# A change to a kernel

A Trainium2 kernel in Tile for eight cores. Each change is traced through the code before it is run; then its result is given, and at the end why.

## The inputs

From the reference program:

~~~python
D_MODEL = 1024
BATCH = 1
SEQ = 512
DEPTH = 1
S5_WIDTH = 512
S5_GROUP = 16
S5_GROUPS = S5_WIDTH // S5_GROUP
S5_STATE = 64
S5_DT_MIN = 1e-3
S5_DT_MAX = 1e-1
DA_HEADS = 4
DA_HEAD_DIM = 64
DA_V_DIM = 2 * DA_HEAD_DIM
DA_QK_WIDTH = DA_HEADS * 2 * DA_HEAD_DIM
DA_V_WIDTH = DA_HEADS * DA_V_DIM
DA_SUBLN_EPS = 1e-5
Q_BLOCK = 128
RW_HEAD = 64
RW_WIDTH = 512
RW_HEADS = RW_WIDTH // RW_HEAD
RW_DECAY_LORA = 32
RW_A_LORA = 32
RW_V_LORA = 32
RW_G_LORA = 96
RW_LN_EPS = 64e-5
RW_SHIFT_WIDTH = 3 * RW_WIDTH + RW_DECAY_LORA + RW_A_LORA + RW_G_LORA
N_BRANCH = 3
BRANCH_WIDTH = 512
IN_S5_END = S5_WIDTH
IN_Q_END = IN_S5_END + DA_QK_WIDTH
IN_K_END = IN_Q_END + DA_QK_WIDTH
IN_V_END = IN_K_END + DA_V_WIDTH
IN_RW_END = IN_V_END + RW_SHIFT_WIDTH
N_IN = IN_RW_END + N_BRANCH * D_MODEL
RW_R_END = RW_WIDTH
RW_K_END = 2 * RW_WIDTH
RW_V_END = 3 * RW_WIDTH
RW_W_END = RW_V_END + RW_DECAY_LORA
RW_A_END = RW_W_END + RW_A_LORA
NORM_EPS = 1e-6
~~~

The reference program's inputs, by name, type and shape, before any split over the cores:

~~~text
x: bfloat16 [1, 512, 1024]
norm1_g: bfloat16 [1, 1024]
w_in: bfloat16 [1, 1024, 6816]
s5_lambda_re: bfloat16 [1, 32, 64]
s5_lambda_im: bfloat16 [1, 32, 64]
s5_log_dt: bfloat16 [1, 32]
s5_b_re: bfloat16 [1, 32, 64, 16]
s5_b_im: bfloat16 [1, 32, 64, 16]
s5_c_re: bfloat16 [1, 32, 16, 64]
s5_c_im: bfloat16 [1, 32, 16, 64]
s5_d: bfloat16 [1, 512]
s5_w_glu: bfloat16 [1, 512, 512]
da_q_gain: bfloat16 [1, 2, 64]
da_k_gain: bfloat16 [1, 2, 64]
da_lambda: bfloat16 [1, 4, 64]
da_subln_g: bfloat16 [1, 128]
rw_mu: bfloat16 [1, 1696]
rw_w0: bfloat16 [1, 512]
rw_w2: bfloat16 [1, 32, 512]
rw_a0: bfloat16 [1, 512]
rw_a2: bfloat16 [1, 32, 512]
rw_g2: bfloat16 [1, 96, 512]
rw_k_k: bfloat16 [1, 512]
rw_k_a: bfloat16 [1, 512]
rw_r_k: bfloat16 [1, 8, 64]
rw_ln_g: bfloat16 [1, 512]
rw_ln_b: bfloat16 [1, 512]
rw_v0: bfloat16 [0, 512]
rw_v1: bfloat16 [0, 512, 32]
rw_v2: bfloat16 [0, 32, 512]
w_branch: bfloat16 [1, 3, 512, 1024]
w_out: bfloat16 [1, 1024, 1024]
norm2_g: bfloat16 [1, 1024]
w_ffn_in: bfloat16 [1, 1024, 5632]
w_ffn_out: bfloat16 [1, 2816, 1024]
~~~

## The kernel

This version passes the check below. Parts that the changes do not touch are left out, as marked.

~~~python
import contextlib
import itertools
import math
import re
import numpy as np
import ml_dtypes
import concourse.bass as bass
from concourse import mybir
BF = mybir.dt.bfloat16
F = mybir.dt.float32
I32 = mybir.dt.int32
AF = mybir.ActivationFunctionType
ALU = mybir.AluOpType
AX = mybir.AxisListType
A8 = ("core_a", "core_b", "hbm")
GROUPS = [list(range(8))]
def input_shard_spec():
    return {
        "s5_lambda_re": (None, A8, None),
        "s5_lambda_im": (None, A8, None),
        "s5_log_dt": (None, A8),
        "s5_b_re": (None, A8, None, None),
# ... lines 23 to 39 left out
def _consts():
    i = np.arange(128)[:, None]
    j = np.arange(128)[None, :]
    same = (i // 64) == (j // 64)
    cols = {}
    cols["ident"] = (i == j)
    cols["blk"] = same
    cols["blkc"] = (i == j) - same / 64.0
    cols["mean128"] = np.full((128, 1), 1 / 128.0)
    cols["pair"] = (i % 64) == (j % 64)
    up = same & (i < j)
    upi = same & (i <= j)
    cols["mask4"] = np.concatenate([up, upi, up, upi], 1)
    for s in (1, 2, 4, 8, 16, 32):
        m = ((i // (2 * s)) == (j // (2 * s))) & ((i // s) % 2 == 1) & ((j // s) % 2 == 0)
        cols["low%d" % s] = m
    cols["up1"] = cols["low1"].T
    cols["blk2"] = (i // 64) == np.arange(2)[None, :]
    rst = np.ones((128, 256))
    rst[:, ::64] = 0.0
    cols["rst"] = rst
    off = {}
    ii = np.arange(128)[:, None]
    for n_ in ("E1",):
        e1 = np.zeros((128, 4, 240))
        for g in range(4):
            for c in range(16):
                e1[16 * g + c, g, 112 + c] = 1
        cols["E1"] = e1.reshape(128, -1)
    rr = np.zeros((128, 8, 112))
    for t in range(8):
        for c in range(16):
            rr[16 * t + c, t, 48 + c] = 1
    cols["RR"] = rr.reshape(128, -1)
    cols["J"] = (ii % 16 == j % 16) & (ii // 16 == 7 - j // 16)
    cols["nv"] = np.broadcast_to(np.concatenate([np.arange(9), 8 * np.arange(1, 65)])[None, :], (128, 73))
    mats = []
    n = 0
    for k, v in cols.items():
        v = np.asarray(v, np.float32)
        off[k] = (n, v.shape[1])
        n += v.shape[1]
        mats.append(v)
    tab = np.concatenate(mats, 1).astype(ml_dtypes.bfloat16)
    kk = np.arange(256)[None, :]
    qi = np.arange(128)[:, None]
    lo_t = np.where(kk <= qi, 0.0, -1e30)
    hi_t = np.where(kk <= 128 + qi, 0.0, -1e30)
    one, zero = np.ones((128, 1)), np.zeros((128, 1))
    am = np.stack([np.concatenate(v, 1) for v in ((lo_t, hi_t, one, zero), (hi_t, lo_t, zero, one))], 0).astype(ml_dtypes.bfloat16)
    return tab, off, am
_ORDER = (
    "R42WR4B5RBRBRB2RB2RBRBR3BRBR6BRBR3BR3BR5B4RBR25WR8BARBRARBR2AR2AR2AR3AWA2B3ARAR3AWA13B4ABAR2BR2ABABARBABABRAB2"
    "RBAB2RB2A10RBAR4ARARBARAR2ABR3BRBARARBRABRABRA33RBAR2AB2A10B10R3B5ARB3RBAB2R2WARABRB2AB3A21RA5RA4WAR3A2RARARAR"
    "B3RB3A2B4RBWB26ABAR4B5AB2RB9R2ARBAWARA2B6RB7AB3R2ABA5R4BR4B15RB9RBRBRB2R12BRARBR5BR7B2R4BRBABRB3ABR7B8RAR4ABAR"
    "BR7BR5BA3RA2BR7ABAR5B3AB24RB11R7B27R2B2R3BABRBA4R3ABR4B2ABR5BRBAR7B9AR5BRBAR7BR6BR11BR5BR27BR5BR6BR5BR2BR4B3RB"
    "R2BRABAR2BRAB2R3BA3R2ABRAR5A3RBR4BRBRBRBRBRBRBRBRBR3BA7B5ARB2A5BAB25A5R2"
)
def _merge(streams, order):
    for key, n in re.findall(r"([A-Z])(\d*)", order):
        for _ in range(int(n or 1)):
            next(streams[key], None)
    for g in streams.values():
        for _ in g:
            pass
def kernel(tc, ins, outs):
    nc = tc.nc
    V, S, PE, P = nc.vector, nc.scalar, nc.tensor, nc.gpsimd
    SP = nc.sync
    tab, off, am = _consts()
    tab_d = nc.inline_tensor(tab, name="ctab")
    am_d = nc.inline_tensor(am, name="amask")
    with (
        tc.sbuf_pool(name="c", bufs=1) as cp,
        tc.sbuf_pool(name="w", bufs=2) as wp,
        tc.psum_pool(name="psr", bufs=4) as pr_,
        tc.psum_pool(name="psb", bufs=1) as pb_,
        tc.psum_pool(name="psa", bufs=3) as pa_,
        contextlib.ExitStack() as es,
    ):
        def T(shape, dt=BF, name=None, tag=None):
            return cp.tile(shape, dt, name=name, tag=tag or name)
        def PS(shape, dt=F):
            return pr_.tile(shape, dt, name="ps", tag="ps")
        def PB(shape, dt=F):
            return pb_.tile(shape, dt, name="pb", tag="pb")
        def PA(shape, dt=F):
            return pa_.tile(shape, dt, name="pa", tag="pa")
        ncol = tab.shape[1]
        ct = T([128, ncol], BF, "ct")
        def C(name, n=None):
            o, w = off[name]
            return ct[:, o:o + (n or w)]
        ctr = itertools.count()
        def rsq(y, x):
            t = T([128, 8], F, "nt%d" % next(ctr))
            n = x.shape[1]
            V.tensor_scalar(out=y.bitcast(I32), in0=x.bitcast(I32), scalar1=-0.5, scalar2=float(0x5F3759DF), op0=ALU.mult, op1=ALU.add)
            yield
            for _ in range(2):
                V.tensor_tensor(out=t[:, 0:n], in0=y, in1=y, op=ALU.mult)
                yield
                V.scalar_tensor_tensor(out=t[:, 0:n], in0=t[:, 0:n], scalar=-0.5, in1=x, op0=ALU.mult, op1=ALU.mult)
                yield
                V.scalar_tensor_tensor(out=y, in0=t[:, 0:n], scalar=1.5, in1=y, op0=ALU.add, op1=ALU.mult)
                yield
        def now(gen):
            for _ in gen:
                pass
        xs = []
        xin = ins["x"][0].rearrange("(t p) d -> t p d", p=128)
        for t in range(4):
            x_t = T([128, 1024], BF, "x%d" % t)
            (SP if t < 2 else S).dma_start(out=x_t[:], in_=xin[t])
            xs.append(x_t)
        S.dma_start(out=ct[:, 0:128], in_=tab_d[:, 0:128])
        pid_pe = PE.partition_id()
        pid = SP.partition_id()
        prg = T([8, 128], BF, "prg")
        S.dma_start(out=prg[:], in_=ins["norm1_g"][0].rearrange("(k p) -> k p", p=128))
# ... lines 160 to 162 left out
        S.dma_start(out=ct[:, off["nv"][0]:], in_=tab_d[:, off["nv"][0]:])
        ldt = T([128, 4], BF, "ldt")
        P.dma_start(out=ldt[:], in_=ins["s5_log_dt"][0:1, :].to_broadcast([128, 4]))
        P.dma_start(out=prB[0:2, :], in_=ins["s5_lambda_re"][0].rearrange("(s g) p -> s (g p)", s=2))
        P.dma_start(out=prB[2:4, :], in_=ins["s5_lambda_im"][0].rearrange("(s g) p -> s (g p)", s=2))
# ... lines 168 to 171 left out
        RW = 2048
        def loadw(name, start, n):
            t_ = T([128, 8, n], BF, name)
            SP.dma_start(out=t_[:], in_=wi[:, :, bass.ds(start, n)] if not isinstance(start, int) else wi[:, :, start:start + n])
            return t_
# ... lines 177 to 181 left out
        xT = T([128, 8, 514], BF, "xT")
        rsB = T([128, 514], F, "rsB")
        Bz = T([128, 2, 2, 240], BF, "Bz")
        Bp = T([128, 4, 2, 64], BF, "Bp")
        Kp = T([128, 4, 2, 64], BF, "Kp")
# ... lines 187 to 189 left out
        def row2(eng, tile_, r, ap):
            eng.dma_start(out=tile_[r:r + 1, :].rearrange("o (d c) -> o d c", d=2), in_=ap.unsqueeze(1).to_broadcast([1, 2, 64]))
        def setrow(tile_, names):
            for i, n in enumerate(names):
                prow[n] = (tile_, i)
# ... lines 195 to 200 left out
        wlo = loadw("wlo", RW + 1536, 160)
        wk = loadw("wk", RW + 512 + pid * 64, 64)
        wr = loadw("wr", RW + pid * 64, 64)
        wv = loadw("wv", RW + 1024 + pid * 64, 64)
        SP.dma_start(out=ct[:, 128:off["E1"][0]], in_=tab_d[:, 128:off["E1"][0]])
# ... lines 206 to 212 left out
        P.dma_start(out=prA[4:5, 0:96], in_=mu[0:1, 1600:1696])
# ... lines 214 to 217 left out
        P.dma_start(out=g2w[:], in_=ins["rw_g2"][0])
# ... lines 219 to 221 left out
        SP.dma_start(out=br_[:], in_=ins["s5_b_re"][0].rearrange("(s g) p c -> (g p) s c", s=2))
        SP.dma_start(out=bi_[:], in_=ins["s5_b_im"][0].rearrange("(s g) p c -> (g p) s c", s=2))
# ... lines 224 to 227 left out
        SP.dma_start(out=ct[:, off["E1"][0]:off["nv"][0]], in_=tab_d[:, off["E1"][0]:off["nv"][0]])
        wkk = loadw("wkk", 1024 + head * 128, 128)
        wq = loadw("wq", 512 + head * 128, 128)
        wvv = loadw("wvv", 1536 + head * 128, 128)
        amk = T([128, 514], BF, "amk")
        SP.dma_start(out=amk[:], in_=am_d[bass.ds(par, 1), :, :].rearrange("o p k -> p (o k)"))
        SP.dma_start(out=prC[0:1, :], in_=ins["da_q_gain"][0:1].rearrange("o a b -> o (a b)"))
        SP.dma_start(out=prC[1:2, :], in_=ins["da_k_gain"][0:1].rearrange("o a b -> o (a b)"))
        SP.dma_start(out=prC[2:3, :], in_=ins["da_subln_g"][0:1, :])
        SP.dma_start(out=prC[3:7, :].rearrange("g (q c) -> g q c", q=8), in_=ins["s5_d"][0].rearrange("(g c) -> g c", g=4).unsqueeze(1).to_broadcast([4, 8, 16]))
        lvB = T([128, 4, 64], BF, "lvB")
        SP.dma_start(out=lvB[:].rearrange("p a b -> p (a b)"), in_=ins["da_lambda"].rearrange("o a b -> o (a b)").to_broadcast([128, 256]))
        wglu = T([128, 8, 64], BF, "wglu")
        wbA = T([128, 8, 128], BF, "wbA")
        wbB = T([128, 4, 128], BF, "wbB")
        wbC = T([128, 8, 128], BF, "wbC")
        for h in range(2):
            SP.dma_start(out=wglu[64 * h:64 * h + 64], in_=ins["s5_w_glu"][0].rearrange("(r c) m -> c r m", c=64))
        wg = [loadw("wg%d" % n, 3744 + n * 1024 + pid * 128, 128) for n in range(3)]
        for h in range(2):
            SP.dma_start(out=wbA[64 * h:64 * h + 64], in_=ins["w_branch"][0, 0].rearrange("(r c) m -> c r m", c=64))
            SP.dma_start(out=wbC[64 * h:64 * h + 64], in_=ins["w_branch"][0, 2].rearrange("(r c) m -> c r m", c=64))
        SP.dma_start(out=wbB[:], in_=ins["w_branch"][0, 1].rearrange("(r c) m -> c r m", c=128))
        wo = T([128, 8, 1024], BF, "wo")
        SP.dma_start(out=wo[:], in_=ins["w_out"][0].rearrange("(r c) m -> c r m", c=128))
        xr = T([128, 512], BF, "xr")
        g2B = T([128, 512], BF, "g2B")
        for h in range(2):
            SP.dma_start(out=xr[64 * h:64 * h + 64, :], in_=ins["x"][0, bass.ds(pid * 64, 64), 512 * h:512 * h + 512])
            SP.dma_start(out=g2B[64 * h:64 * h + 64, :], in_=ins["norm2_g"][0:1, 512 * h:512 * h + 512].to_broadcast([64, 512]))
        wfg = T([128, 8, 352], BF, "wfg")
        wfu = T([128, 8, 352], BF, "wfu")
        wfi = ins["w_ffn_in"][0].rearrange("(k p) c -> p k c", p=128)
        SP.dma_start(out=wfg[:], in_=wfi[:, :, bass.ds(pid * 352, 352)])
        SP.dma_start(out=wfu[:], in_=wfi[:, :, bass.ds(pid * 352 + 2816, 352)])
        yga, yaa, yba, yca = (T([128, 8, 256], BF, n) for n in ("yga", "yaa", "yba", "yca"))
        ma = T([128, 8, 64], BF, "ma")
        AG = "R p f -> S p R f"
        def bcast(cc, i, dst, src, **kw):
            n = cc.remote_dma_broadcast_einops(dst, src, remote_sem=cc.sems[i], **kw)
            cc.wait_inc(cc.sems[i], n, acquire=[dst])
        cc1 = es.enter_context(tc.collective(replica_groups=GROUPS, shared_outs=[yga[:], yaa[:], yba[:], yca[:], ma[:]], sems=5))
        ident = C("ident")
        V.memset(kc[:], 0.0)
        S.activation(kc[:, 7:8], kc[:, 6:7], AF.Exp)
        idf = T([128, 128], F, "idf")
        P.tensor_copy(idf[:], ident)
        prf = T([128, 128], F, "prf")
        g1c = T([128, 8], F, "g1c")
        ss = T([128, 4], F, "ss")
        mse = T([128, 4], F, "mse")
        rs1 = T([128, 4], F, "rs1")
        pgc = PS([128, 8], BF)
        PE.transpose(pgc[:], prg[:], ident[0:8, 0:8])
        V.tensor_copy(g1c[:], pgc[:])
        def bcol(dst, col_):
            PE.matmul(dst, col_.to_broadcast([128, 128]), idf[:], start=True, stop=True)
        def gfold(eng, w_ap, n):
            eng.tensor_tensor(out=w_ap, in0=w_ap, in1=g1c[:].unsqueeze(2).to_broadcast([128, 8, n]), op=ALU.mult)
        pcs = {}
        def col(name):
            t_, r = prow[name]
            return pcs[t_][:, r:r + 1]
        def pcol(nm, t_, ps):
            pp = ps([128, 32], BF)
            PE.transpose(pp[:], t_[:], ident[0:32, 0:32])
            pc = T([128, 32], F, "pc" + nm)
            V.tensor_copy(pc[:], pp[:])
            pcs[nm] = pc
            return pc
        def bcol2(dst, c2):
            for c in range(2):
                PE.matmul(dst[64 * c:64 * c + 64], c2[:, c:c + 1].to_broadcast([128, 64]), idf[:], start=True, stop=True)
        whl = T([128, 4, 8, 128], BF, "whl")
        gt = T([128, 3, 512], BF, "gt")
        pcd = T([128, 16], F, "pcd")
        pcA_d = T([128, 16], F, "pcA_d")
        def proj_fold(w, m0, m):
            z = PS([128, 257])
            for k in range(8):
                for h in range(2):
                    PE.matmul(z[64 * h:64 * h + 64, :], w[:, k, m0:m0 + m], xT[:, k, 1 + 256 * h:258 + 256 * h], start=k == 0, stop=k == 7)
                    yield
            return z
        def shift(z, mi, out, h, p=128, sfx=""):
            zs = T([128, 257], F, "zs" + sfx)
            if h is None:
                V.tensor_tensor(out=zs[:], in0=z[:], in1=rsF[:], op=ALU.mult)
                yield
            else:
                V.tensor_tensor(out=zs[0:p], in0=z[0:p], in1=rsB[0:p, 1 + 256 * h:258 + 256 * h], op=ALU.mult)
                yield
            t1 = T([128, 256], F, "sh" + sfx)
            S.activation(t1[0:p, :], zs[0:p, 1:257], AF.Copy, scale=pcA_d[0:p, mi:mi + 1])
            yield
            V.scalar_tensor_tensor(out=out, in0=zs[0:p, 0:256], scalar=pcs["A"][0:p, mi:mi + 1], in1=t1[0:p, :], op0=ALU.mult, op1=ALU.add)
            yield
# ... lines 325 to 329 left out
        def stream_r():
            for t in range(4):
                junk = wp.tile([128, 1024], BF, name="junk")
                pt = PS([128, 8, 128], BF)
                for k in range(8):
                    PE.transpose(pt[:, k, :], xs[t][:, 128 * k:128 * k + 128], ident)
                    yield
                if t % 2 == 0:
                    S.activation(junk[:], xs[t][:], AF.Square, accum_out=ss[:, t:t + 1])
                    yield
                    V.tensor_copy(xT[:, :, 2 + 128 * t:130 + 128 * t], pt[:])
                    yield
                else:
                    V.scalar_tensor_tensor(out=junk[:], in0=xs[t][:], scalar=1.0, in1=xs[t][:], op0=ALU.mult, op1=ALU.mult, accum_out=ss[:, t:t + 1])
                    yield
                    S.copy(xT[:, :, 2 + 128 * t:130 + 128 * t], pt[:])
                    yield
            V.tensor_scalar(out=mse[:], in0=ss[:], scalar1=1.0 / 1024, scalar2=1e-6, op0=ALU.mult, op1=ALU.add)
            yield
            gfold(V, wlo[:, :, 0:64], 64)
            yield
            yield from rsq(rs1[:], mse[:])
            prb = PS([128, 512])
            for t in range(4):
                bcol(prb[:, 128 * t:128 * t + 128], rs1[:, t:t + 1])
                yield
            gfold(V, wk[:], 64)
            yield
            V.tensor_copy(rsF[0:64, 1:257], prb[0:64, 0:256])
            yield
            V.tensor_copy(rsF[64:128, :], prb[64:128, 255:512])
            yield
            S.copy(rsB[:, 2:514], prb[:])
            yield
            zl = yield from proj_fold(wlo, 0, 64)
            zk = yield from proj_fold(wk, 0, 64)
            gfold(V, wr[:], 64)
            yield
            gfold(V, wv[:], 64)
            yield
            zr = yield from proj_fold(wr, 0, 64)
            zv = yield from proj_fold(wv, 0, 64)
            pc = pcol("A", prA, PA)
            yield
            V.tensor_scalar(out=pcA_d[:, 0:5], in0=pc[:, 0:5], scalar1=-1.0, scalar2=1.0, op0=ALU.mult, op1=ALU.add)
            yield
            V.tensor_scalar(out=pcA_d[:, 5:7], in0=pc[:, 5:7], scalar1=0.5, scalar2=None, op0=ALU.mult)
            yield
            V.tensor_scalar(out=pcA_d[:, 7:8], in0=col("k_a"), scalar1=-1.0, scalar2=1.0, op0=ALU.mult, op1=ALU.add)
            yield
            k_ = T([128, 256], BF, "k_")
            lo = T([128, 256], BF, "lo")
            yield from shift(zl, 3, lo[:], None)
            yield from shift(zk, 1, k_[:], None)
            kk2 = wp.tile([128, 256], BF, name="kk2", tag="t5")
            S.activation(kk2[:], k_[:], AF.Square, scale=col("k_k"))
            yield
            pkk = PS([128, 2, 2])
            for j in range(2):
                PE.matmul(pkk[:, j, :], kk2[:, 128 * j:128 * j + 128], C("blk2"), start=True, stop=True)
                yield
            kns = T([128, 8], F, "kns")
            V.tensor_scalar(out=kns[:, 0:4], in0=pkk[:].rearrange("p a b -> p (a b)"), scalar1=1e-24, scalar2=None, op0=ALU.max)
            yield
            yield from rsq(kns[:, 4:8], kns[:, 0:4])
            kn = PS([128, 256])
            for j in range(2):
# ... lines 397 to 400 left out
            yield
            yield from shift(zr, 0, r_[:], None)
            yield from shift(zv, 2, v_[:], None)
            lot = T([128, 256], BF, "lot")
            S.activation(lot[:], lo[:], AF.Tanh)
# ... lines 406 to 436 left out
            PL = T([128, 4], F, "PL")
# ... lines 438 to 441 left out
            AR = T([128, 2, 2, 128], BF, "AR")
# ... lines 443 to 447 left out
            def j2(ap):
                return ap.rearrange("p (j t) -> p j t", j=2)
            def c4(ap):
                return ap.rearrange("p (c t) -> p c t", c=4)
# ... lines 452 to 470 left out
            MB = T([128, 4, 512], BF, "MB")
            Tm = [T([128, 2, 128], BF, "Tm%d" % h) for h in range(2)]
            TT = [T([128, 2, 128], BF, "TT%d" % h) for h in range(2)]
            idb = ident.unsqueeze(1).to_broadcast([128, 2, 128])
            def mk(name):
                return C(name).unsqueeze(1).to_broadcast([128, 2, 128])
# ... lines 477 to 512 left out
            def tk(i):
                return ptk[:, i].rearrange("p j (h c) -> p h j c", h=2)
# ... lines 515 to 530 left out
            for lv in (2, 4, 8, 16, 32):
                for h in range(2):
                    pg = PS([128, 2, 128])
                    for j in range(2):
                        PE.matmul(pg[:, j, :], MB[:, 2 * h + j, 0:128], Tm[h][:, j, :], start=True, stop=True)
                        yield
                    Gm = wp.tile([128, 2, 128], BF, name="Gm%d" % h)
                    V.tensor_tensor(out=Gm[:], in0=pg[:], in1=mk("low%d" % lv), op=ALU.mult)
                    yield
                    pT2 = PS([128, 2, 2, 128])
                    pTT, pT = pT2[:, 0], pT2[:, 1]
                    for j in range(2):
                        PE.matmul(pTT[:, j, :], ident, TT[h][:, j, :], start=True, stop=False)
                        yield
                        PE.matmul(pTT[:, j, :], Gm[:, j, :], TT[h][:, j, :], start=False, stop=True)
                        yield
                        if lv < 32:
                            PE.matmul(pT[:, j, :], TT[h][:, j, :], ident, start=True, stop=False)
                            yield
                            PE.matmul(pT[:, j, :], TT[h][:, j, :], Gm[:, j, :], start=False, stop=True)
                            yield
                    V.tensor_copy(TT[h][:], pTT)
# ... lines 553 to 556 left out
            WU = T([128, 4, 2, 64], BF, "WU")
            for h in range(2):
                pWU = PS([128, 2, 128])
                for j in range(2):
                    b = 2 * h + j
                    PE.matmul(pWU[:, j, :], TT[h][:, j, :], AXt[:, b].rearrange("p a c -> p (a c)"), start=True, stop=True)
                    yield
                V.tensor_copy(WU[:, 2 * h:2 * h + 2].rearrange("p b a c -> p b (a c)"), pWU[:])
                yield
            dg = T([128, 4, 64], BF, "dg")
            for h in range(2):
                hs = slice(64 * h, 64 * h + 64)
                V.tensor_tensor(out=dg[hs], in0=ident[hs, hs].unsqueeze(1).to_broadcast([64, 4, 64]), in1=PL[hs].unsqueeze(2).to_broadcast([64, 4, 64]), op=ALU.mult)
                yield
            QT = T([128, 256], BF, "QT")
            Mt = T([128, 4, 64], BF, "Mt")
            Cs = T([128, 4, 64], F, "Cs")
            Sb = T([128, 4, 64], BF, "Sb")
            pCM = PS([128, 2, 4, 64])
            pMt, pC = pCM[:, 0], pCM[:, 1]
            pQ = PS([128, 256])
            yp = [PS([128, 256]) for h in range(2)]
            for h in range(2):
                hs = slice(64 * h, 64 * h + 64)
                for j in range(2):
                    b = 2 * h + j
                    for c2 in range(2):
                        c = 2 * b + c2
                        if c == 7:
                            continue
                        hd, sl = (c + 1) // 4, (c + 1) % 4
                        PE.matmul(pC[64 * hd:64 * hd + 64, sl, :], Bp[:, b, c2, :], WU[:, b, 1, :], start=True, stop=False)
                        yield
                        PE.matmul(pC[64 * hd:64 * hd + 64, sl, :], Kp[:, b, c2, :], Vt[:, b, :], start=False, stop=True)
                        yield
                    PE.matmul(pMt[hs, 2 * j:2 * j + 2, :], WU[:, b, 0, :], Bp[:, b].rearrange("p a c -> p (a c)"), start=True, stop=True)
                    yield
                for j in range(2):
                    b = 2 * h + j
                    PE.matmul(pQ[hs, 128 * j:128 * j + 128], WU[:, b, 0, :], MB[:, b, 128:256], start=True, stop=True)
                    yield
                for j in range(2):
                    b = 2 * h + j
                    PE.matmul(yp[h][hs, 128 * j:128 * j + 128], WU[:, b, 1, :], MB[:, b, 128:256], start=j == 0, stop=False, skip_group_check=True)
                    yield
                    PE.matmul(yp[h][hs, 128 * j:128 * j + 128], Vt[:, b, :], MB[:, b, 384:512], start=False, stop=False, skip_group_check=True)
                    yield
                V.tensor_tensor(out=Mt[hs], in0=pMt[hs], in1=dg[hs], op=ALU.add)
                yield
                V.tensor_tensor(out=j2(QT[hs]), in0=j2(pQ[hs]), in1=AR[hs, :, 1, :], op=ALU.add)
                yield
            S.copy(Sb[0:64, 1, :], pC[0:64, 1, :])
# ... lines 609 to 613 left out
            for c in range(1, 8):
                h, ci = c // 4, c % 4
                hs = slice(64 * h, 64 * h + 64)
                if c < 7:
                    hd, sl = (c + 1) // 4, (c + 1) % 4
                    ds_ = slice(64 * hd, 64 * hd + 64)
                    pS = PS([128, 64])
                    PE.matmul(pS[ds_, :], Mt[hs, ci, :], Sb[hs, ci, :], start=True, stop=True)
                    yield
                    V.tensor_tensor(out=Sb[ds_, sl, :], in0=pS[ds_, :], in1=Cs[ds_, sl, :], op=ALU.add)
                    yield
                PE.matmul(yp[h][hs, 64 * ci:64 * ci + 64], Sb[hs, ci, :], QT[hs, 64 * ci:64 * ci + 64], start=False, stop=ci == 3, skip_group_check=True)
                yield
            ysb = T([128, 256], BF, "ysb")
# ... lines 628 to 634 left out
            ysq = wp.tile([128, 256], BF, name="ysq", tag="t5")
# ... lines 636 to 662 left out
        def stream_b():
# ... lines 664 to 672 left out
            def s(i):
                return sp[:, :, i]
# ... lines 675 to 721 left out
            E_ = T([128, 2, 2, 9], F, "E_")
# ... lines 723 to 756 left out
            def bv3(i):
                return bw[:, i, :].rearrange("p (s c) -> p s c", s=2)
# ... lines 759 to 775 left out
            CA = T([128, 2, 2, 9, 16], BF, "CA")
            def cprod(dst, n, a, neg):
                sh = [128, 2, n, 16]
                t1 = T([128, 2, 9, 16], F, "cp1")
                t2 = T([128, 2, 9, 16], F, "cp2")
                def e(i):
                    return E_[:, i, :, 0:n].unsqueeze(3).to_broadcast(sh)
                def b(i):
                    return a(i).unsqueeze(2).to_broadcast(sh)
# ... lines 785 to 811 left out
            RR = C("RR").rearrange("p (i m) -> p i m", i=8)
# ... lines 813 to 817 left out
            U = T([128, 4, 64], BF, "U")
# ... lines 819 to 867 left out
            X = T(sh4, BF, "X")
# ... lines 869 to 951 left out
            tg = wp.tile([128, 256], BF, name="tg")
# ... lines 953 to 967 left out
        def stream_a():
# ... lines 969 to 1067 left out
            for j in range(2):
                n = 256 * (j + 1)
                pr = []
                for c in range(2):
# ... lines 1072 to 1082 left out
                    pe_ = wp.tile([128, 512], BF, name="pe%d" % c, tag=("junk", "xn")[c])
# ... lines 1084 to 1094 left out
                for b in range(2 * (j + 1)):
                    PE.transpose(patt[:, 2 * j + b, :], pr[1][:, 128 * b:128 * b + 128], ident)
                    yield
            atT = T([128, 6, 128], BF, "atT")
            V.tensor_copy(atT[:], patt[:])
            yield
            po = PA([128, 256])
            for j in range(2):
                for b in range(2 * (j + 1)):
                    PE.matmul(po[:, 128 * j:128 * j + 128], vt[:, b, :], atT[:, 2 * j + b, :], start=b == 0, stop=b == 2 * j + 1)
                    yield
            osq = T([128, 256], BF, "osq")
            S.activation(osq[:], po[:], AF.Square)
            yield
            pos = PA([128, 2])
            for j in range(2):
                PE.matmul(pos[:, j:j + 1], osq[:, 128 * j:128 * j + 128], C("mean128", 1), start=True, stop=True)
# ... lines 1112 to 1114 left out
            yield
            yield from rsq(os_[:, 2:4], os_[:, 0:2])
            orp = PA([128, 256])
            for j in range(2):
                bcol(orp[:, 128 * j:128 * j + 128], os_[:, 2 + j:3 + j])
# ... lines 1120 to 1125 left out
            yield
            bcast(cc1, 2, yba[:], ob[:], repeat=AG)
            yield
        def stream_w():
            gfold(P, wlo[:, :, 64:160], 96)
            yield
            for i, w_ in enumerate((wkk, wq)):
                P.tensor_tensor(out=whl[:, 2 * i], in0=w_[:], in1=g1c[:].unsqueeze(2).to_broadcast([128, 8, 128]), op=ALU.mult)
                yield
            gfold(P, wvv[:], 128)
            yield
            for n in range(3):
                gfold(P, wg[n][:], 128)
                yield
            P.tensor_copy(prf[:], C("pair"))
            yield
        with tc.manual_schedule(engines={mybir.EngineType.PE, mybir.EngineType.Activation, mybir.EngineType.DVE, mybir.EngineType.Pool}):
            _merge({"R": stream_r(), "B": stream_b(), "A": stream_a(), "W": stream_w()}, _ORDER)
        wfod = ins["w_ffn_out"][0].rearrange("(r q) m -> q r m", q=352)
        shared = ["x0", "x1", "x2", "x3", "Bz", "sX1", "sX2", "wq", "wkk", "wvv", "wlo", "wg0", "wg1", "wg2"]
        wfo = {}
        i = 0
        for t in range(3):
            n = min(128, 352 - 128 * t)
            for q in range(2):
                if t == 0:
                    wt = T([128, 4, 1024], BF, "wfoq%d" % q, tag=("xT", "whl")[q])
                    SP.dma_start(out=wt[0:n], in_=wfod[128 * t:128 * t + n, 4 * q:4 * q + 4])
                    for r in range(4):
                        wfo[t, 4 * q + r] = wt[:, r, :]
                    continue
                rs_ = list(range(4 * q, 4 * q + 4))
                if (t, q) == (2, 1):
                    wt = T([128, 2, 1024], BF, "wfop", tag="MB")
                    SP.dma_start(out=wt[0:n], in_=wfod[128 * t:128 * t + n, 6:8])
                    wfo[t, 6], wfo[t, 7] = wt[:, 0, :], wt[:, 1, :]
                    rs_ = rs_[:2]
                for r in rs_:
                    wt = T([128, 1024], BF, "wfo%d" % i, tag=shared[i])
                    SP.dma_start(out=wt[0:n], in_=wfod[128 * t:128 * t + n, r])
                    wfo[t, r] = wt
                    i += 1
        mg = T([128, 512], F, "mg")
        mgb = T([128, 512], BF, "mgb")
        pB = PS([128, 512])
        for t in range(4):
            for hd in range(4):
                PE.matmul(pB[:, 128 * t:128 * t + 128], wbB[:, hd, :], yba[:, 2 * hd + (0, 1, 1, 0)[t], 128 * (t // 2):128 * (t // 2) + 128], start=hd == 0, stop=hd == 3)
        V.tensor_tensor(out=mg[:], in0=pB[:], in1=gt[:, 1, :], op=ALU.mult)
        for (w_, ya, n, last) in ((wbA, yaa, 0, False), (wbC, yca, 2, True)):
            pr = [PS([128, 256]) for h in range(2)]
            for r in range(8):
                for h in range(2):
                    hs = slice(64 * h, 64 * h + 64)
                    PE.matmul(pr[h][:], w_[hs, r, :], ya[hs, r, :], start=r == 0, stop=r == 7)
            for h in range(2):
                sl = slice(256 * h, 256 * h + 256)
                tm = wp.tile([128, 256], F, name="tm", tag="sh")
                V.tensor_tensor(out=tm[:], in0=pr[h][:], in1=gt[:, n, sl], op=ALU.mult)
                V.tensor_tensor(out=(mgb if last else mg)[:, sl], in0=tm[:], in1=mg[:, sl], op=ALU.add)
        bcast(cc1, 4, ma[:], mgb[:].rearrange("p (s f) -> p s f", s=8), rearrange="R p S f -> S p R f")
        es.close()
        ha = T([128, 8, 512], BF, "ha", tag="hT")
        aat = [T([128, 8, 64], BF, "aa%d" % t) for t in range(3)]
        cc2 = es.enter_context(tc.collective(replica_groups=GROUPS, shared_outs=[ha[:]] + [a[:] for a in aat], sems=5))
        px = PS([128, 512])
        for r in range(8):
            for h in range(2):
                PE.matmul(px[64 * h:64 * h + 64, :], ma[:, r, :], wo[:, r, 512 * h:512 * h + 512], start=r == 0, stop=r == 7)
        x2 = T([128, 512], F, "x2r", tag="gt")
        V.tensor_tensor(out=x2[:], in0=px[:], in1=xr[:], op=ALU.add)
        jk = T([128, 512], BF, "jk", tag="ks2")
        s2 = T([128, 1], F, "s2")
        S.activation(jk[:], x2[:], AF.Square, accum_out=s2[:])
        ps2 = PS([128, 1])
        PE.matmul(ps2[:], prf[:], s2[:], start=True, stop=True)
        r2 = T([128, 1], F, "r2")
        x2m = T([128, 1], F, "x2m")
        V.tensor_scalar(out=x2m[:], in0=ps2[:], scalar1=1.0 / 1024, scalar2=1e-6, op0=ALU.mult, op1=ALU.add)
        now(rsq(r2[:], x2m[:]))
        h2 = T([128, 512], BF, "h2", tag="kT")
        V.scalar_tensor_tensor(out=h2[:], in0=x2[:], scalar=r2[:], in1=g2B[:], op0=ALU.mult, op1=ALU.mult)
        ph2 = PS([128, 4, 128], BF)
        for j in range(4):
            PE.transpose(ph2[:, j, :], h2[:, 128 * j:128 * j + 128], ident)
        h2T = T([128, 4, 128], BF, "h2T")
        V.tensor_copy(h2T[:], ph2[:])
        bcast(cc2, 0, ha[:], h2T[:].rearrange("p j q -> p (j q)"), repeat=AG)
        hav = ha[:].rearrange("p r (j h q) -> p r j h q", j=4, h=2)
        px3 = PS([128, 512])
        aas = []
        for t in range(3):
            n = min(128, 352 - 128 * t)
            pg = PS([128, 512])
            pu_ = PS([128, 512])
            for (w_, dst) in ((wfg, pg), (wfu, pu_)):
                for k in range(8):
                    PE.matmul(dst[0:n, :], w_[:, k, 128 * t:128 * t + n], hav[:, :, k % 4, k // 4, :], start=k == 0, stop=k == 7)
            sl_ = wp.tile([128, 512], F, name="sl", tag="junk")
            S.activation(sl_[0:n, :], pg[0:n, :], AF.Silu)
            aT = T([128, 512], BF, "aT%d" % t, tag=("Bp", "Kp", "AXt")[t])
            if n < 128:
                P.memset(aT[n:128, :], 0.0)
            V.tensor_tensor(out=aT[0:n, :], in0=pu_[0:n, :], in1=sl_[0:n, :], op=ALU.mult)
            aa = aat[t]
            bcast(cc2, 1 + t, aa[:], aT[:].rearrange("p (s f) -> p s f", s=8), rearrange="R p S f -> S p R f")
            aas.append((aa, n))
        for t in range(3):
            aa, n = aas[t]
            for r in range(8):
                for h in range(2):
                    PE.matmul(px3[64 * h:64 * h + 64, :], aa[0:n, r, :], wfo[t, r][0:n, 512 * h:512 * h + 512], start=t == 0 and r == 0, stop=t == 2 and r == 7)
        of = T([128, 512], BF, "of", tag="ks2")
        V.tensor_tensor(out=of[:], in0=px3[:], in1=x2[:], op=ALU.add)
        oa = ha
        bcast(cc2, 4, oa[:], of[:], repeat=AG)
        for h in range(2):
            SP.dma_start(out=outs[0][0, :, 512 * h:512 * h + 512].rearrange("(r q) f -> q r f", r=8), in_=oa[64 * h:64 * h + 64])
~~~

## The check

Each version is built for the chip and then run in the instruction-level simulator with its race detector on. The run must end, and the outputs must be finite and agree with the reference within bounds. A version can fail by a data race, a semaphore race, a deadlock, NaN or inf, wrong values, a read of memory that it has not written, or a refusal by the build. The simulator fills memory that was never written with NaN and refuses most reads of bytes that still belong to an earlier tile. Tile gives a tile its slot at its first write; tiles of one tag take their slots in the order in which the code first writes them, while other ready work may be reordered; a deadlock over slots is found when the kernel is built. The race detector takes semaphore waits and drains, with what follows from them, as order. Queue order serves between TensorE's matmuls and transposes, except in the row-tile case below; on another engine it does not order a compute instruction's write after an earlier compute instruction's read, whatever the distance. It also counts as data races, when nothing orders them, two engines on one PSUM bank and 32-partition quadrant, reads included; two matmuls from different row tiles of one tiling mode into one bank and quadrant; and two Pool instructions in which different Q7 cores both read or both write the same 16 partitions, the cores being counted from each operand's start partition. A wait on an engine's compute instruction covers its earlier compute instructions. Most reads of SBUF or PSUM bytes last written under another tensor's name are refused, padding included.

## Change 1, to the kernel above

~~~diff
--- before.py
+++ after.py
@@ -89,19 +89,18 @@
     am = np.stack([np.concatenate(v, 1) for v in ((lo_t, hi_t, one, zero), (hi_t, lo_t, zero, one))], 0).astype(ml_dtypes.bfloat16)
     return tab, off, am
 _ORDER = (
-    "R42WR4B5RBRBRB2RB2RBRBR3BRBR6BRBR3BR3BR5B4RBR25WR8BARBRARBR2AR2AR2AR3AWA2B3ARAR3AWA13B4ABAR2BR2ABABARBABABRAB2"
-    "RBAB2RB2A10RBAR4ARARBARAR2ABR3BRBARARBRABRABRA33RBAR2AB2A10B10R3B5ARB3RBAB2R2WARABRB2AB3A21RA5RA4WAR3A2RARARAR"
-    "B3RB3A2B4RBWB26ABAR4B5AB2RB9R2ARBAWARA2B6RB7AB3R2ABA5R4BR4B15RB9RBRBRB2R12BRARBR5BR7B2R4BRBABRB3ABR7B8RAR4ABAR"
-    "BR7BR5BA3RA2BR7ABAR5B3AB24RB11R7B27R2B2R3BABRBA4R3ABR4B2ABR5BRBAR7B9AR5BRBAR7BR6BR11BR5BR27BR5BR6BR5BR2BR4B3RB"
-    "R2BRABAR2BRAB2R3BA3R2ABRAR5A3RBR4BRBRBRBRBRBRBRBRBR3BA7B5ARB2A5BAB25A5R2"
+    "F4R49F17R30WR14WRARAR19A3R2BR14BR4B2R6BR4B4F8RB5AB4R3BWRABRBRA2RA2BA2RA7B2ABA2RBABABF8R2B2RBR2AR3BABRBA2B3RBA4"
+    "RB2A3BA3B4A2BA2BAB7R2B2RB2RABRB3ABAB3RB2AR2BR5ABR4BARARAR2B2RB2RB2RB2R2BR4BRB3R3BR4BR7ARB6RBRFRB4R4BR3AB7RBRB2"
+    "F4B2R3BR3BR2B3R2B4RB2R2AB2RBR7BRBRB2RB5RB2R2B5RBR6B2R2B5RBRB3RB5RABR9B13RB12ABRB2R2ABRABR2BRB2A2BRBRBRF3B2RB2R"
+    "B7ABAB2RA2R2BRA2RBRARA2RARA2BR3ARARABRA4RBARAR5AR2AR2AB3AB16AB2R2B3RBABRBRBR5B5RAB2ARA2B7RBAWB3RB7RB2RB3A2RB8R"
+    "B2ABRA2B5RBA3BR2AB7RBAR2BA2BABRA5R3A2RABRA2RA7RA4RAR3AR4BAR2A2RA2RBR4ARAR2BA3B2A2BA2RARA3R2AR2BA2WA3BABRABRBR2"
+    "A2R3AR2AR2BRA2BRABABARABRABRBRABAR2A7RABR3B3A2R2B3R2ARABABRBWRA2BR2B4RB5ARA2RABABRBR2B2RB5RAR2A2BAR4B2WA5BRBFR"
+    "2A3BAB2AWAB2RA2RARA2RBRB3A2"
 )
 def _merge(streams, order):
     for key, n in re.findall(r"([A-Z])(\d*)", order):
         for _ in range(int(n or 1)):
             next(streams[key], None)
-    for g in streams.values():
-        for _ in g:
-            pass
 def kernel(tc, ins, outs):
     nc = tc.nc
     V, S, PE, P = nc.vector, nc.scalar, nc.tensor, nc.gpsimd
@@ -112,13 +111,24 @@
     with (
         tc.sbuf_pool(name="c", bufs=1) as cp,
         tc.sbuf_pool(name="w", bufs=2) as wp,
-        tc.psum_pool(name="psr", bufs=4) as pr_,
-        tc.psum_pool(name="psb", bufs=1) as pb_,
-        tc.psum_pool(name="psa", bufs=3) as pa_,
+        tc.psum_pool(name="psr", bufs=3) as pr_,
+        tc.psum_pool(name="psb", bufs=2) as pb_,
+        tc.psum_pool(name="psa", bufs=2) as pa_,
+        tc.psum_pool(name="psf", bufs=1) as pf_,
         contextlib.ExitStack() as es,
     ):
         def T(shape, dt=BF, name=None, tag=None):
             return cp.tile(shape, dt, name=name, tag=tag or name)
+        fz = T([128, 2], BF, "fz")
+        V.memset(fz[:], 0.0)
+        pf = pf_.tile([128, 512], F, name="pf")
+        def warm(n, cols):
+            for _ in range(n):
+                PE.matmul(pf[:, 0:cols], fz[:, 0:1].to_broadcast([128, 128]), fz[:, 0:1].to_broadcast([128, cols]), start=True, stop=True)
+        def warmer():
+            while True:
+                yield
+                warm(1, 256)
         def PS(shape, dt=F):
             return pr_.tile(shape, dt, name="ps", tag="ps")
         def PB(shape, dt=F):
@@ -277,6 +287,7 @@
         ss = T([128, 4], F, "ss")
         mse = T([128, 4], F, "mse")
         rs1 = T([128, 4], F, "rs1")
+        warm(10, 512)
         pgc = PS([128, 8], BF)
         PE.transpose(pgc[:], prg[:], ident[0:8, 0:8])
         V.tensor_copy(g1c[:], pgc[:])
@@ -363,12 +374,6 @@
             yield
             zl = yield from proj_fold(wlo, 0, 64)
             zk = yield from proj_fold(wk, 0, 64)
-            gfold(V, wr[:], 64)
-            yield
-            gfold(V, wv[:], 64)
-            yield
-            zr = yield from proj_fold(wr, 0, 64)
-            zv = yield from proj_fold(wv, 0, 64)
             pc = pcol("A", prA, PA)
             yield
             V.tensor_scalar(out=pcA_d[:, 0:5], in0=pc[:, 0:5], scalar1=-1.0, scalar2=1.0, op0=ALU.mult, op1=ALU.add)
@@ -380,7 +385,13 @@
             k_ = T([128, 256], BF, "k_")
             lo = T([128, 256], BF, "lo")
             yield from shift(zl, 3, lo[:], None)
+            gfold(V, wr[:], 64)
+            yield
+            zr = yield from proj_fold(wr, 0, 64)
             yield from shift(zk, 1, k_[:], None)
+            gfold(V, wv[:], 64)
+            yield
+            zv = yield from proj_fold(wv, 0, 64)
             kk2 = wp.tile([128, 256], BF, name="kk2", tag="t5")
             S.activation(kk2[:], k_[:], AF.Square, scale=col("k_k"))
             yield
@@ -575,7 +586,7 @@
             pCM = PS([128, 2, 4, 64])
             pMt, pC = pCM[:, 0], pCM[:, 1]
             pQ = PS([128, 256])
-            yp = [PS([128, 256]) for h in range(2)]
+            yp = [PS([128, 256])] * 2
             for h in range(2):
                 hs = slice(64 * h, 64 * h + 64)
                 for j in range(2):
@@ -1140,7 +1151,7 @@
             P.tensor_copy(prf[:], C("pair"))
             yield
         with tc.manual_schedule(engines={mybir.EngineType.PE, mybir.EngineType.Activation, mybir.EngineType.DVE, mybir.EngineType.Pool}):
-            _merge({"R": stream_r(), "B": stream_b(), "A": stream_a(), "W": stream_w()}, _ORDER)
+            _merge({"R": stream_r(), "B": stream_b(), "A": stream_a(), "W": stream_w(), "F": warmer()}, _ORDER)
         wfod = ins["w_ffn_out"][0].rearrange("(r q) m -> q r m", q=352)
         shared = ["x0", "x1", "x2", "x3", "Bz", "sX1", "sX2", "wq", "wkk", "wvv", "wlo", "wg0", "wg1", "wg2"]
         wfo = {}
@@ -1165,79 +1176,86 @@
                     SP.dma_start(out=wt[0:n], in_=wfod[128 * t:128 * t + n, r])
                     wfo[t, r] = wt
                     i += 1
-        mg = T([128, 512], F, "mg")
-        mgb = T([128, 512], BF, "mgb")
-        pB = PS([128, 512])
-        for t in range(4):
-            for hd in range(4):
-                PE.matmul(pB[:, 128 * t:128 * t + 128], wbB[:, hd, :], yba[:, 2 * hd + (0, 1, 1, 0)[t], 128 * (t // 2):128 * (t // 2) + 128], start=hd == 0, stop=hd == 3)
-        V.tensor_tensor(out=mg[:], in0=pB[:], in1=gt[:, 1, :], op=ALU.mult)
-        for (w_, ya, n, last) in ((wbA, yaa, 0, False), (wbC, yca, 2, True)):
-            pr = [PS([128, 256]) for h in range(2)]
+        with tc.manual_schedule(engines={mybir.EngineType.PE}):
+            mg = T([128, 512], F, "mg")
+            mgb = T([128, 512], BF, "mgb")
+            pB = PS([128, 512])
+            for t in range(4):
+                for hd in range(4):
+                    PE.matmul(pB[:, 128 * t:128 * t + 128], wbB[:, hd, :], yba[:, 2 * hd + (0, 1, 1, 0)[t], 128 * (t // 2):128 * (t // 2) + 128], start=hd == 0, stop=hd == 3)
+            V.tensor_tensor(out=mg[:], in0=pB[:], in1=gt[:, 1, :], op=ALU.mult)
+            for (w_, ya, n, last, pool) in ((wbA, yaa, 0, False, PA), (wbC, yca, 2, True, PB)):
+                pr = [pool([128, 256]) for h in range(2)]
+                for r in range(8):
+                    for h in range(2):
+                        hs = slice(64 * h, 64 * h + 64)
+                        PE.matmul(pr[h][:], w_[hs, r, :], ya[hs, r, :], start=r == 0, stop=r == 7)
+                for h in range(2):
+                    sl = slice(256 * h, 256 * h + 256)
+                    tm = wp.tile([128, 256], F, name="tm", tag="sh")
+                    V.tensor_tensor(out=tm[:], in0=pr[h][:], in1=gt[:, n, sl], op=ALU.mult)
+                    V.tensor_tensor(out=(mgb if last else mg)[:, sl], in0=tm[:], in1=mg[:, sl], op=ALU.add)
+            bcast(cc1, 4, ma[:], mgb[:].rearrange("p (s f) -> p s f", s=8), rearrange="R p S f -> S p R f")
+            es.close()
+            ha = T([128, 8, 512], BF, "ha", tag="hT")
+            aat = [T([128, 8, 64], BF, "aa%d" % t) for t in range(3)]
+            cc2 = es.enter_context(tc.collective(replica_groups=GROUPS, shared_outs=[ha[:]] + [a[:] for a in aat], sems=5))
+            warm(5, 512)
+            px = PS([128, 512])
             for r in range(8):
                 for h in range(2):
-                    hs = slice(64 * h, 64 * h + 64)
-                    PE.matmul(pr[h][:], w_[hs, r, :], ya[hs, r, :], start=r == 0, stop=r == 7)
+                    PE.matmul(px[64 * h:64 * h + 64, :], ma[:, r, :], wo[:, r, 512 * h:512 * h + 512], start=r == 0, stop=r == 7)
+            x2 = T([128, 512], F, "x2r", tag="gt")
+            V.tensor_tensor(out=x2[:], in0=px[:], in1=xr[:], op=ALU.add)
+            jk = T([128, 512], BF, "jk", tag="ks2")
+            s2 = T([128, 1], F, "s2")
+            S.activation(jk[:], x2[:], AF.Square, accum_out=s2[:])
+            warm(5, 512)
+            ps2 = PS([128, 1])
+            PE.matmul(ps2[:], prf[:], s2[:], start=True, stop=True)
+            r2 = T([128, 1], F, "r2")
+            x2m = T([128, 1], F, "x2m")
+            V.tensor_scalar(out=x2m[:], in0=ps2[:], scalar1=1.0 / 1024, scalar2=1e-6, op0=ALU.mult, op1=ALU.add)
+            now(rsq(r2[:], x2m[:]))
+            h2 = T([128, 512], BF, "h2", tag="kT")
+            V.scalar_tensor_tensor(out=h2[:], in0=x2[:], scalar=r2[:], in1=g2B[:], op0=ALU.mult, op1=ALU.mult)
+            warm(7, 512)
+            ph2 = PS([128, 4, 128], BF)
+            for j in range(4):
+                PE.transpose(ph2[:, j, :], h2[:, 128 * j:128 * j + 128], ident)
+            h2T = T([128, 4, 128], BF, "h2T")
+            V.tensor_copy(h2T[:], ph2[:])
+            bcast(cc2, 0, ha[:], h2T[:].rearrange("p j q -> p (j q)"), repeat=AG)
+            warm(8, 512)
+            hav = ha[:].rearrange("p r (j h q) -> p r j h q", j=4, h=2)
+            px3 = PS([128, 512])
+            aas = []
+            for t in range(3):
+                n = min(128, 352 - 128 * t)
+                pg = PA([128, 512])
+                pu_ = PB([128, 512])
+                for (w_, dst) in ((wfg, pg), (wfu, pu_)):
+                    for k in range(8):
+                        PE.matmul(dst[0:n, :], w_[:, k, 128 * t:128 * t + n], hav[:, :, k % 4, k // 4, :], start=k == 0, stop=k == 7)
+                sl_ = wp.tile([128, 512], F, name="sl", tag="junk")
+                S.activation(sl_[0:n, :], pg[0:n, :], AF.Silu)
+                aT = T([128, 512], BF, "aT%d" % t, tag=("Bp", "Kp", "AXt")[t])
+                if n < 128:
+                    P.memset(aT[n:128, :], 0.0)
+                V.tensor_tensor(out=aT[0:n, :], in0=pu_[0:n, :], in1=sl_[0:n, :], op=ALU.mult)
+                aa = aat[t]
+                bcast(cc2, 1 + t, aa[:], aT[:].rearrange("p (s f) -> p s f", s=8), rearrange="R p S f -> S p R f")
+                aas.append((aa, n))
+            for t in range(3):
+                aa, n = aas[t]
+                if t:
+                    warm(4, 512)
+                for r in range(8):
+                    for h in range(2):
+                        PE.matmul(px3[64 * h:64 * h + 64, :], aa[0:n, r, :], wfo[t, r][0:n, 512 * h:512 * h + 512], start=t == 0 and r == 0, stop=t == 2 and r == 7)
+            of = T([128, 512], BF, "of", tag="ks2")
+            V.tensor_tensor(out=of[:], in0=px3[:], in1=x2[:], op=ALU.add)
+            oa = ha
+            bcast(cc2, 4, oa[:], of[:], repeat=AG)
             for h in range(2):
-                sl = slice(256 * h, 256 * h + 256)
-                tm = wp.tile([128, 256], F, name="tm", tag="sh")
-                V.tensor_tensor(out=tm[:], in0=pr[h][:], in1=gt[:, n, sl], op=ALU.mult)
-                V.tensor_tensor(out=(mgb if last else mg)[:, sl], in0=tm[:], in1=mg[:, sl], op=ALU.add)
-        bcast(cc1, 4, ma[:], mgb[:].rearrange("p (s f) -> p s f", s=8), rearrange="R p S f -> S p R f")
-        es.close()
-        ha = T([128, 8, 512], BF, "ha", tag="hT")
-        aat = [T([128, 8, 64], BF, "aa%d" % t) for t in range(3)]
-        cc2 = es.enter_context(tc.collective(replica_groups=GROUPS, shared_outs=[ha[:]] + [a[:] for a in aat], sems=5))
-        px = PS([128, 512])
-        for r in range(8):
-            for h in range(2):
-                PE.matmul(px[64 * h:64 * h + 64, :], ma[:, r, :], wo[:, r, 512 * h:512 * h + 512], start=r == 0, stop=r == 7)
-        x2 = T([128, 512], F, "x2r", tag="gt")
-        V.tensor_tensor(out=x2[:], in0=px[:], in1=xr[:], op=ALU.add)
-        jk = T([128, 512], BF, "jk", tag="ks2")
-        s2 = T([128, 1], F, "s2")
-        S.activation(jk[:], x2[:], AF.Square, accum_out=s2[:])
-        ps2 = PS([128, 1])
-        PE.matmul(ps2[:], prf[:], s2[:], start=True, stop=True)
-        r2 = T([128, 1], F, "r2")
-        x2m = T([128, 1], F, "x2m")
-        V.tensor_scalar(out=x2m[:], in0=ps2[:], scalar1=1.0 / 1024, scalar2=1e-6, op0=ALU.mult, op1=ALU.add)
-        now(rsq(r2[:], x2m[:]))
-        h2 = T([128, 512], BF, "h2", tag="kT")
-        V.scalar_tensor_tensor(out=h2[:], in0=x2[:], scalar=r2[:], in1=g2B[:], op0=ALU.mult, op1=ALU.mult)
-        ph2 = PS([128, 4, 128], BF)
-        for j in range(4):
-            PE.transpose(ph2[:, j, :], h2[:, 128 * j:128 * j + 128], ident)
-        h2T = T([128, 4, 128], BF, "h2T")
-        V.tensor_copy(h2T[:], ph2[:])
-        bcast(cc2, 0, ha[:], h2T[:].rearrange("p j q -> p (j q)"), repeat=AG)
-        hav = ha[:].rearrange("p r (j h q) -> p r j h q", j=4, h=2)
-        px3 = PS([128, 512])
-        aas = []
-        for t in range(3):
-            n = min(128, 352 - 128 * t)
-            pg = PS([128, 512])
-            pu_ = PS([128, 512])
-            for (w_, dst) in ((wfg, pg), (wfu, pu_)):
-                for k in range(8):
-                    PE.matmul(dst[0:n, :], w_[:, k, 128 * t:128 * t + n], hav[:, :, k % 4, k // 4, :], start=k == 0, stop=k == 7)
-            sl_ = wp.tile([128, 512], F, name="sl", tag="junk")
-            S.activation(sl_[0:n, :], pg[0:n, :], AF.Silu)
-            aT = T([128, 512], BF, "aT%d" % t, tag=("Bp", "Kp", "AXt")[t])
-            if n < 128:
-                P.memset(aT[n:128, :], 0.0)
-            V.tensor_tensor(out=aT[0:n, :], in0=pu_[0:n, :], in1=sl_[0:n, :], op=ALU.mult)
-            aa = aat[t]
-            bcast(cc2, 1 + t, aa[:], aT[:].rearrange("p (s f) -> p s f", s=8), rearrange="R p S f -> S p R f")
-            aas.append((aa, n))
-        for t in range(3):
-            aa, n = aas[t]
-            for r in range(8):
-                for h in range(2):
-                    PE.matmul(px3[64 * h:64 * h + 64, :], aa[0:n, r, :], wfo[t, r][0:n, 512 * h:512 * h + 512], start=t == 0 and r == 0, stop=t == 2 and r == 7)
-        of = T([128, 512], BF, "of", tag="ks2")
-        V.tensor_tensor(out=of[:], in0=px3[:], in1=x2[:], op=ALU.add)
-        oa = ha
-        bcast(cc2, 4, oa[:], of[:], repeat=AG)
-        for h in range(2):
-            SP.dma_start(out=outs[0][0, :, 512 * h:512 * h + 512].rearrange("(r q) f -> q r f", r=8), in_=oa[64 * h:64 * h + 64])
+                SP.dma_start(out=outs[0][0, :, 512 * h:512 * h + 512].rearrange("(r q) f -> q r f", r=8), in_=oa[64 * h:64 * h + 64])
~~~

### Trace

1. The diff, hunk by hunk.
 - `_ORDER` is replaced and gains a key F. `_merge` loses its final drain of all generators.
 - PSUM pools go from 4+1+3 to psr 3, psb 2, psa 2, psf 1. New names are `fz`, `pf`, `warm` and `warmer`.
 - `warm(10, 512)` is placed before `pgc`.
 - In `stream_r`, the folds of `wr` and `wv` and projections `zr` and `zv` move between the shifts.
 - `yp` becomes one PS tile, used twice.
 - `warmer()` joins the merge as F.
 - The tail goes inside `manual_schedule` with PE only. The `pr` pairs use PA and PB, `pg` uses PA, `pu_` uses PB, and `warm` calls are added.

2. PSUM space: 3+2+2+1 = 8 tiles of one bank each, and PSUM has 8 banks. `pf` is [128,512] fp32 = 2048 bytes, one bank. `fz` adds 4 bytes per partition before padding. Both fit.

3. Operands of `warm`. `V.memset(fz[:], 0.0)` writes every byte before the first read. `fz[:, 0:1].to_broadcast([128, 128])` is K=128 by M=128 and the moving side has at most 512 columns. Both are bf16 in SBUF with step 0 along the free dimension; `bcol` uses a broadcast stationary operand too. Output `pf[:, 0:cols]` starts at partition 0. Every warm matmul has `start=True`, so the bits it clears lie in `pf`'s bank alone. No other tile has that bank and no engine reads it, so there is neither a collision nor stale data. All use the full array, so no two row tiles meet there.

4. Does `warmer` hang tracing? It is `while True`, and the old drain would never have ended on it. The drain is gone and each F asks for one `next`. The first `next` only reaches the `yield`, so F4 emits 3 matmuls. Tracing is finite.

5. Without the drain, does the order still finish every stream? `stream_w` has 1 (wlo) + 2 (whl) + 1 (wvv) + 3 (wg) + 1 (prf) = 8 yields. W occurs in the new string after R30, R14 and R3B in its first line, in `BAW` of the fourth, `BA2W` of the fifth, `RBW` and `B2W` of the sixth, and `AWA` of the last: 8. The last fold and the `prf` copy are therefore emitted. The old string also has 8. The lengths of B, A and much of R depend on left-out lines. An exact W count fits a recorded order, but does not prove the other three; that stays a residual risk.

6. PS slots at the start of `stream_r`, now 3. Yields: 4 × 10 = 40 for the tiles, 1 + 1 + 7 = 49, `prb` to 53, four copies and folds to 57, `zl` to 73, `zk` to 89. Live at `zk`: `prb` (both rsF copies and rsB already issued), `zl`, `zk`. `zr` is first written after `shift(zl, ...)`, whose multiply by `rsF` is the only read of `zl`. Then `zk`, `zr`: two live. `shift(zk, ...)` ends `zk` before `zv`: `zr`, `zv` live. `pkk` makes three. `kn` needs a fourth tile, but `kns` has read `pkk` by then, so a slot returns. Leaving the old order in place would have held `zl`, `zk`, `zr` and `zv` together; the move is what makes 3 sufficient.

7. `zs` and the `sh` tile have one slot each. Each new shift waits for readers that were traced earlier, so no cycle arises. `wr` is still folded before `proj_fold(wr, ...)`, and `wv` likewise.

8. PA is now 2, and `pcol("A", prA, PA)` is in `stream_r`. Could stream A hold both slots there? That call is in the 90th R step. The order gives R49 and R30 (79), then R14 (80 to 93), before the first A. No A tile exists then, and `pcol` reads its tile without yielding. Within A, the printed end has `po` live with `pos`, then with `orp`. `pos` must feed `os_` through left-out lines before `rsq`, so two suffice. `patt` with score tiles depends on left-out lines.

9. One `yp` bank for both heads. For h=0 the outputs are partitions 0–63, quadrants 0 and 1; for h=1 they are 64–127, quadrants 2 and 3. `start=j == 0` on h=1 clears bits while h=0 is still an open group. Does it lose h=0's sum? The Trainium skill's PSUM page gives the zero region as bank × written quadrants, so quadrants 0 and 1 keep their bits. For j=1, columns 128–255 have clear bits and the first write overwrites, then `Vt` adds. `skip_group_check=True` is present on each.

10. Row tiles in that bank: c=1, 2, 3 use `Sb[0:64]` into partitions 0–63; c=4 to 7 use `Sb[64:128]` into 64–127. The two row tiles never share a quadrant, as the check requires for a conflict. Earlier K=128 matmuls are another tiling mode, ordered by the PE queue.

11. PS slots there: `pCM`, `pQ`, `yp` = 3. `pS` at c=1 needs one back. `Mt` and `QT` are read out before the loop; the `pC` copy starts at `S.copy(Sb[0:64, 1, :], ...)` and `Cs`, filled in left-out lines, is needed by the first add. `pQ` at least is free, so `pS` proceeds. At c=3 `pS` uses row tile 0 into 64–127 and c=4 row tile 64 into the same partitions. If c=4 takes c=3's slot, the V add has read it, and `Sb` for c=4 comes from that add, so they are ordered. In the level loop, `pg` and `pT2` need two. The peak in left-out lines 477–512 cannot be formed.

12. Tail slots in PE order. `pB` is PS; the `wbA` pair fills both PA slots and the `wbC` pair both PB slots, so the two row tiles 0 and 64 of each pair write separate banks. `pg` at t=0 and 1 waits for the V reads of the first pair; at t=2 for Silu of t=0, traced before. `pu_` is the same in PB. `px`, `ps2`, `ph2`, `px3`: each earlier one but `px3` is read before the third successor. No wait points forward.

13. Does a `warm` sit in front of something its own wait needs? `warm` depends on `fz` only. `px` waits for `ma`, sent from `mgb`, whose matmuls precede. The `hav` matmuls wait for `h2T`, whose transposes precede. The last loop waits for `aa`, whose `pg` and `pu_` matmuls precede on every core. PE order has no cross-core cycle.

14. `es.close()` and the second `enter_context` now lie inside the PE manual block, and `cc2` closes after it. The semaphores and broadcasts keep their order. The Trainium skill does not say how the builder treats this nesting; nothing printed forbids it.

15. Weighing: no printed line gives a fault. The riskiest new access is the h=1 start in the shared `yp` bank, closed by `hs` keeping the heads in different quadrants. Residual risks, in order met: slot peaks with 3 PS and 2 PA tiles in left-out lines, then stream lengths without the drain. The forecast is a pass.

Verdict before the run: it passes the check (chance of passing: 80 in 100).

### Result

The version passed the check.

## Why change 1 passed

A near version deadlocked:

~~~text
concourse.bass_interp.DeadlockException: Deadlock detected!
Tile ps_458 (needed by I-459, InstMatmult from kernel.py::320) is waiting for a slot of tag 'ps' (without tag= or offset=, a tile's tag is its name) of pool 'psr' (bufs=3); all of that tag's slots are held by ps_385, ps_409, ps_433.
Tile wfoq0_1583 (needed by I-1584, InstDMACopy from kernel.py::1164) is waiting for a slot of tag 'xT' of pool 'c' (bufs=1); all of that tag's slots are held by xT_144.
Tile wfoq1_1585 (needed by I-1586, InstDMACopy from kernel.py::1164) is waiting for a slot of tag 'whl' of pool 'c' (bufs=1); all of that tag's slots are held by whl_270.
[cut]
~~~

From that version to this one (the hunks that bear on the fault; 2 others are left out):

~~~diff
--- before.py
+++ after.py
@@ -375,10 +375,4 @@
             zl = yield from proj_fold(wlo, 0, 64)
             zk = yield from proj_fold(wk, 0, 64)
-            gfold(V, wr[:], 64)
-            yield
-            gfold(V, wv[:], 64)
-            yield
-            zr = yield from proj_fold(wr, 0, 64)
-            zv = yield from proj_fold(wv, 0, 64)
             pc = pcol("A", prA, PA)
             yield
@@ -392,5 +386,11 @@
             lo = T([128, 256], BF, "lo")
             yield from shift(zl, 3, lo[:], None)
+            gfold(V, wr[:], 64)
+            yield
+            zr = yield from proj_fold(wr, 0, 64)
             yield from shift(zk, 1, k_[:], None)
+            gfold(V, wv[:], 64)
+            yield
+            zv = yield from proj_fold(wv, 0, 64)
             kk2 = wp.tile([128, 256], BF, name="kk2", tag="t5")
             S.activation(kk2[:], k_[:], AF.Square, scale=col("k_k"))
~~~

The easiest place to break is the slot budget of tag `ps`, cut from 4 to 3 while the R stream projects four tensors. In the passing order `shift(zl, 3, lo[:], None)` stands before `zr = yield from proj_fold(wr, 0, 64)`, and `shift(zk, 1, k_[:], None)` before `zv`. Each shift holds the only read of its tile, so at most two of the four are live.

The near version projected `zl`, `zk`, `zr` and `zv` first. Its message shows ps_458 wanted by a proj_fold matmul while ps_385, ps_409 and ps_433 hold all three slots. These are likely `zv` against `zl`, `zk` and `zr`, since the readers of `prb` come before `zl`. The read that frees `zl` is a Vector instruction behind the `pcA_d` operations. Those need the transpose of `pcol("A", prA, PA)`, which PE has behind `zv`. The manual schedule fixes both queues, so the cycle is closed. The rule comes from the message and from the order in the code: a slot whose tile is still to be read is freed only by reads that can run without the waiting instruction. The waiting wfoq0 and wfoq1 tiles are likely followers. Tile found this while building, so nothing reached a chip.

The trace in hindsight. Step 6 decided it. It counts 53, 57, 73 and 89 yields, finds `zk` and `zr`, then `zr` and `zv`, live, and says the old order "would have held" all four together; the near run bears that out. The 8 yields of `stream_w` match the 8 W entries, and `pcol("A", ...)` falls on R step 90, before the first A. In step 9 the shared `yp` bank is kept sound by `hs`: the starts clear different quadrants, a rule from the Trainium skill's PSUM page. Steps 5, 8 and 11 left stream lengths and slot peaks to left-out lines, and step 14 left the nesting to the builder; the pass settles these for the build and the simulator. The chip was not run.

To carry over. When a manually ordered kernel loses a PSUM slot, count the tiles of that tag between first write and last read in stream order. Check that the read freeing a slot does not depend, through another engine, on a TensorE instruction queued behind the one that waits for it.
